# Transformer block: sparse attention, retention heads, output projection and feed-forward layer

A Trainium2 kernel in Tile, and a series of changes to it. Each change is traced through the code, then its result is given.

The projection products are made of three float32r matmuls per operand pair, because each operand is stored, as in `split`, as a rounded part from ScalarE and a remainder from VectorE. The start phase normalises x into `Hh` and `Hl`, `groups` forms the key, value and query projections from seven block products per group, and a `Driver` then steps through the remaining projections while a `Side` object interleaves the attention and retention units between their matmuls. Weights arrive by DMA into rotating tiles, projections and bias rows pass through DRAM tiles such as `pd`, `vd` and `rd`, and sums are kept in PSUM banks. Under `tc.manual_schedule()` the order of the code matters for slots: tiles of one tag share `bufs` slots, and a slot passes on when every access of its earlier tile is done. Waits between engines come from the recorded reads and writes of each tile.

## The inputs

The reference program's inputs, by name, type and shape:

~~~text
x: float32 [1, 512, 2048]
norm_mix_pre: float32 [1, 2048]
w_in: float32 [1, 2048, 6680]
cmp_pe_k: float32 [1, 32, 128]
cmp_w1_k: float32 [1, 4096, 128]
cmp_b1_k: float32 [1, 128]
cmp_w2_k: float32 [1, 128, 128]
cmp_pe_v: float32 [1, 32, 128]
cmp_w1_v: float32 [1, 4096, 128]
cmp_b1_v: float32 [1, 128]
cmp_w2_v: float32 [1, 128, 128]
t5_bias: float32 [32, 8]
w_out: float32 [1, 2048, 2048]
norm_mix_post: float32 [1, 2048]
norm_mlp_pre: float32 [1, 2048]
w_up: float32 [1, 2048, 8192]
w_down: float32 [1, 8192, 2048]
norm_mlp_post: float32 [1, 2048]
~~~

## The kernel

This version passes the check below. Parts that the changes do not touch are left out, as marked.

~~~python
from collections import deque
from contextlib import ExitStack
import numpy as np
import concourse.bass as bass
import concourse.tile as tile
from concourse import mybir
from concourse._compat import with_exitstack
F32 = mybir.dt.float32
F32R = mybir.dt.float32r
AF = mybir.ActivationFunctionType
ALU = mybir.AluOpType
AX = mybir.AxisListType.X
P = 128
S = 512
NT = S // P
DM = 2048
KT = DM // P
DFF = 4 * DM
HA, NG, DK = 8, 2, 128
HR, DR = 4, 256
NCMP, STRIDE, CBLK = 31, 16, 32
NEG = -1e30
EPS = 1e-6
KC = 2
NSLAB = KT // KC
RD = 640
LAST = 384
OFF_KV = HA * DK
OFF_GATE = OFF_KV + 6 * NG * DK
OFF_QR = OFF_GATE + 3 * HA
OFF_KR = OFF_QR + HR * DR
OFF_VR = OFF_KR + HR * DR
OFF_GR = OFF_VR + HR * DR
# ... lines 34 to 53 left out
class Side:
    def __init__(self):
        self.units, self.a, self.b = [], 0, 0
        self.ga = self.gb = None
    def add(self, a, b, ready=lambda: True, ready_b=lambda: True):
        self.units.append((a, b, ready, ready_b))
    def first(self):
        while self.a < len(self.units) and self.a <= self.b + 1:
            if self.ga is None:
                if not self.units[self.a][2]():
                    return False
                self.ga = self.units[self.a][0]()
            if next(self.ga, "end") != "end":
                return True
            self.ga, self.a = None, self.a + 1
        return False
    def second(self):
        while self.b < self.a:
            if self.gb is None:
                if not self.units[self.b][3]():
                    return False
                self.gb = self.units[self.b][1]()
            if next(self.gb, "end") != "end":
                return True
            self.gb, self.b = None, self.b + 1
        return False
    def step(self):
        b = self.second()
        return self.first() or b
    def drain(self, units=None, firsts=0):
        while self.b < (len(self.units) if units is None else units) or self.a < firsts:
            at = self.a + self.b
            assert self.step() or self.a + self.b > at
@with_exitstack
def block_kernel(ctx: ExitStack, tc: tile.TileContext, x, norm_mix_pre, w_in, cmp_pe_k, cmp_w1_k, cmp_b1_k,
# ... lines 89 to 93 left out
    PS = bass.MemoryType.PSUM
    ctx.enter_context(tc.manual_schedule())
    keep = ctx.enter_context(tc.tile_pool(name="keep", bufs=1))
    wctx = ExitStack()
    wr = wctx.enter_context(tc.tile_pool(name="wr", bufs=3, side="right"))
    dram = ctx.enter_context(tc.tile_pool(name="dram", bufs=1, space=bass.MemoryType.DRAM))
    mmctx, pctx = ExitStack(), ExitStack()
    mm = mmctx.enter_context(tc.tile_pool(name="mm", bufs=4, space=PS))
    pp = pctx.enter_context(tc.tile_pool(name="pp", bufs=1, space=PS, side="right"))
    misc = keep.tile([P, P + 1 + NT], F32, name="misc")
# ... lines 104 to 106 left out
    Hh = keep.tile([P, KT, S], F32R, name="Hh")
    Hl = keep.tile([P, KT, S], F32R, name="Hl")
    g3T = keep.tile([P, KT], F32, name="g3T")
    keep.tile([P, 8], F32, name="gap_h")
    mixd = dram.tile([DM, S], F32, name="mixd")
    ud = dram.tile([7, DFF // 512, P, 512], F32, name="ud")
    def split(hi, lo, src):
        nc.scalar.copy(hi, src)
        nc.vector.tensor_sub(lo, src, hi.bitcast(F32))
    def rows_of(t):
        return slice(t * P, (t + 1) * P)
    def wide(g, c0, n):
        return bass.AP(tensor=g.tensor, offset=g.offset + c0, ap=[[0, P], [1, n]])
    def mm3(ps, ah, al, bh, bl, first, last, more=False):
        nc.tensor.matmul(ps, ah, bh, start=first, stop=False, skip_group_check=more)
        nc.tensor.matmul(ps, ah, bl, start=False, stop=False, skip_group_check=more)
        nc.tensor.matmul(ps, al, bh, start=False, stop=last, skip_group_check=more)
    def inv_root(dst, ss, tmp, n, scale):
        nc.vector.tensor_scalar(tmp, ss, scale, EPS, op0=ALU.mult, op1=ALU.add)
        nc.gpsimd.tensor_tensor(dst, tmp, mhalf[:, :n], op=ALU.pow)
    def bank(tag, bufs=1):
        return pp.tile([P, S], F32, name=tag, tag=tag, bufs=bufs)
    class Slab:
        def __init__(self, w, row, cols, pool, scale=None):
            self.w, self.row, self.cols, self.pool, self.scale = w, row, cols, pool, scale
        def fetch(self, raw=None):
            self.raw = wr.tile([P, KC, S], F32, name="raw") if raw is None else raw
            n = 0
            for c0, c in self.cols:
                nc.sync.dma_start(self.raw[:, :, n:n + c], self.w[self.row:self.row + KC * P, c0:c0 + c].rearrange(
                    "(k p) n -> p k n", p=P))
                n += c
        def load(self):
            if not hasattr(self, "raw"):
                self.fetch()
            raw, n = self.raw, sum(c for _, c in self.cols)
            pool, width = self.pool()
            if pool is wp:
                hi, lo = (pool.tile([P, SL + 64], F32R, name=name)[:, :SL].rearrange("p (k n) -> p k n", k=KC)
                          for name in ("whi", "wlo"))
            else:
                hi, lo = (pool.tile([P, KC, width], F32R, name=name) for name in ("whi", "wlo"))
            o = 48 if n <= width - 48 else 0
            hi, lo = self.hi, self.lo = hi[:, :, o:o + n], lo[:, :, o:o + n]
            if self.scale is None:
                split(self.hi, self.lo, raw[:, :, :n])
                return
            for kk in range(KC):
                k = self.row // P + kk
                g = self.scale[:, k:k + 1]
                nc.scalar.activation(hi[:, kk, :n], raw[:, kk, :n], AF.Copy, scale=g)
                nc.vector.scalar_tensor_tensor(lo[:, kk, :n], raw[:, kk, :n], g, hi[:, kk, :n].bitcast(F32),
                                               op0=ALU.mult, op1=ALU.subtract)
    def slabs_of(w, cols, pool, row0=0, n=NSLAB, scale=None):
        return [Slab(w, row0 + s * KC * P, cols, pool, scale) for s in range(n)]
    def feat_major(slabs, nf, done, pool=None, before=None):
        ps = []
        def step(s):
            def work():
                if before:
                    before(s)
                if s == 0:
                    ps.extend((pool or mm).tile([P, S], F32, name="mm") for _ in range(nf))
                sb = slabs[s]
                for f in range(nf):
                    for kk in range(KC):
                        k = s * KC + kk
                        mm3(ps[f], sb.hi[:, kk, rows_of(f)], sb.lo[:, kk, rows_of(f)], Hh[:, k, :], Hl[:, k, :],
                            k == 0, k == len(slabs) * KC - 1)
                    if s == len(slabs) - 1:
                        done(f, ps[f])
                    yield
            return work
        return [([slabs[s]], step(s)) for s in range(len(slabs))]
    def tok_major(slabs, width, done, pool=None, A=None, before=None):
        ah, al = A or (Hh, Hl)
        ps = []
        def step(s):
            def work():
                if before:
                    before(s)
                if s == 0:
                    ps.extend((pool or mm).tile([P, S], F32, name="mm") for _ in range(NT))
                sb = slabs[s]
                for t in range(NT):
                    for kk in range(KC):
                        k = s * KC + kk
                        mm3(ps[t][:, :width], ah[:, k, rows_of(t)], al[:, k, rows_of(t)], sb.hi[:, kk, :],
                            sb.lo[:, kk, :], k == 0, k == len(slabs) * KC - 1)
                    if s == len(slabs) - 1:
                        done(t, ps[t])
                    yield
            return work
        return [([slabs[s]], step(s)) for s in range(len(slabs))]
    def tok_outer(slabs, width, done, pool=None, A=None):
        ah, al = A or (Hh, Hl)
        def step(t):
            def work():
                ps = (pool or mm).tile([P, S], F32, name="mm")
                for s, sb in enumerate(slabs):
                    for kk in range(KC):
                        k = s * KC + kk
                        mm3(ps[:, :width], ah[:, k, rows_of(t)], al[:, k, rows_of(t)], sb.hi[:, kk, :],
                            sb.lo[:, kk, :], k == 0, k == len(slabs) * KC - 1)
                    if s == len(slabs) - 1:
                        done(t, ps)
                    yield
            return work
        return [(slabs if t == 0 else [], step(t)) for t in range(NT)]
    ADD = (None, None, (11, 12), (12, 22), (11, 22), None, (11, 21))
    SPLIT = (11, 21, 11, 12, 11, 22, 11)
    ORDER = (0, 2, 1, 4, 3, 5, 6)
    SL = 1024
# ... lines 220 to 225 left out
    def halved(r):
        return [r[:, :SL], r[:, SL:]]
    class Feed:
# ... lines 229 to 252 left out
        def load(self, most=99):
            while most and self.loads and self.free and self.loads[0][-1] <= self.n // 2 + self.ahead:
                most -= 1
                g, q, h, source, _ = self.loads.pop(0)
                r = self.R[g, q, h] = self.free.pop(0)
                src = source(q)
                k = src.shape[1] // 2
                nc.sync.dma_start(r.rearrange("p (k n) -> p k n", k=k), src[:, h * k:(h + 1) * k])
# ... lines 261 to 272 left out
        def advance(self):
            self.load()
            if self.n == 2 * len(self.phases):
                self.low()
                return
            i, s = divmod(self.n, 2)
            g, prod, _ = self.phases[i]
            if ADD[prod] and not self.by_dma(i):
                to, by = (self.R[g, q, s] for q in ADD[prod])
                nc.vector.tensor_add(to, to, by)
            src = self.R[g, SPLIT[prod], s]
            o = self.place(g, prod, s)
            hi = self.pool.tile([P, self.room], F32R, name="whi")[:, o:o + SL]
            lo = self.pool.tile([P, self.room], F32R, name="wlo")[:, o:o + SL]
            nc.scalar.copy(hi, src)
            self.low()
            self.held = hi, lo, src, i, s
            self.n += 1
            if (prod, s) in ((2, 1), (3, 0)):
                for j in range(i, min(i + 5, len(self.phases))):
                    if self.phases[j][:2] == (g, 3 if s else 6) and self.by_dma(j):
                        self.late_sum(j)
# ... lines 295 to 304 left out
        def add(self, slabs, work):
            self.todo.append((self.at + slabs, work))
        def step(self):
            self.at += 1
            due = [w for n, w in self.todo if n <= self.at]
            self.todo = [(n, w) for n, w in self.todo if n > self.at]
            for w in due:
                w()
    side = Side()
    class Driver:
        def __init__(self):
            self.steps, self.at = [], 0
        def run(self, upto=None, ahead=2, pump=None):
            upto = len(self.steps) if upto is None else upto
            while self.at < upto:
                need, work = self.steps[self.at]
                for sb in need:
                    self.load(sb)
                self.ahead(ahead)
                self.at += 1
                for c, _ in enumerate(work()):
                    if pump:
                        pump(c)
        def load(self, sb):
            if not hasattr(sb, "hi"):
                sb.load()
# ... lines 331 to 339 left out
    gw = wctx.enter_context(tc.tile_pool(name="gapw", bufs=1, side="right"))
    gat = gw.tile([P, NT * 3 * HA + 48], F32, name="gat")[:, :NT * 3 * HA].rearrange("p (t h) -> p t h", t=NT)
    wp = wctx.enter_context(tc.tile_pool(name="wp", bufs=3, side="right"))
    pool_a = lambda: (wp, S)
    actx, rctx, ictx, xctx = ExitStack(), ExitStack(), ExitStack(), ExitStack()
    xp = xctx.enter_context(tc.tile_pool(name="start", bufs=1))
    def x_load(t, q):
        if q == 0:
            xts[t] = xp.tile([P, DM], F32, name="xt", tag="P", bufs=2)
# ... lines 349 to 351 left out
    ones = xp.tile([1, P], F32, name="ones")
    nc.vector.memset(ones, 1.0)
    nc.vector.memset(mhalf, -0.5)
    warm = keep.tile([P, NT], F32, name="warm")
    nc.scalar.activation(warm, mhalf, AF.Exp)
    g1 = xp.tile([1, DM], F32, name="g1", tag="P", bufs=2)
# ... lines 358 to 361 left out
    gb = xp.tile([P, DM], F32, name="gb", tag="big")
    def gain(q):
        c = slice(q * 512, (q + 1) * 512)
        ps = mm.tile([P, S], F32, name="mm")
        nc.tensor.matmul(ps, ones, g1[:, c], start=True, stop=True)
        return lambda: nc.vector.tensor_copy(gb[:, c], ps)
# ... lines 368 to 373 left out
    def x_square(t, q):
        if q == 0:
            hx[t] = xp.tile([P, DM if t % 2 else NG * 32 + DM], F32, name="h", tag="qT" if t % 2 else "kT")
            sx[t] = xp.tile([P, 8], F32, name="st", bufs=2)
# ... lines 378 to 385 left out
    vd = dram.tile([2, P, NT, 2, NG * DK], F32R, name="vd")
    def v_done(b, vst):
        def done(t, ps):
            g = gat[:, t, :]
            if b == 0:
                nc.scalar.activation(g, ps[:, NG * DK:NG * DK + 3 * HA], AF.Exp, scale=-1.0)
            v = vst().rearrange("p (a n) -> p a n", a=2)
            split(v[:, 0, :], v[:, 1, :], ps[:, :NG * DK])
            nc.gpsimd.dma_start(vd[:, :, t, b, :].rearrange("a p n -> p a n"), v)
            if b == 0:
                nc.vector.tensor_scalar_add(g, g, 1.0)
                nc.vector.reciprocal(g, g)
                if t == 0:
                    gc = g.rearrange("p (h b) -> p h b", b=3)[:, :, 0]
                    nc.vector.tensor_scalar_mul(gc, gc, rowok)
        return done
    ectx = ExitStack()
    ep = ectx.enter_context(tc.tile_pool(name="early", bufs=NSLAB, reuse_waits="tile"))
    v0 = slabs_of(w_in, [(OFF_KV + 768, NG * DK), (OFF_GATE, 3 * HA)], lambda: (ep, NG * DK + 3 * HA))
    first = tok_outer(v0, NG * DK + 3 * HA, v_done(0, lambda: xp.tile([P, S], F32R, name='vst')))
    v1 = slabs_of(w_in, [(OFF_KV + 1280, 256)], pool_a)
    gains = [gain(q) for q in range(2)]
    v0[0].fetch()
    v0[1].fetch()
    for q in (2, 3):
        c = slice(q * 512, (q + 1) * 512)
        nc.sync.dma_start(gb[:, c], wide(norm_mix_pre, q * 512, 512))
    v0[2].fetch()
    x_load(1, 0)
    x_load(1, 1)
    for i in range(3, NSLAB):
        v0[i].fetch(wp.tile([P, SL + 64], F32, name="raw", tag="whi" if i % 2 else "wlo")[:, :SL].rearrange(
# ... lines 418 to 431 left out
    for n in range(4 * NT):
# ... lines 433 to 452 left out
        if n == 3:
            v1[0].fetch()
            v1[1].fetch()
        if n == 8:
            v1[2].fetch()
        if n in (7, 11):
            v1[n // 11].load()
        next(products, None)
        next(products, None)
        if q == 0:
            products = first[t][1]()
    for _ in products:
        pass
    ectx.close()
    xctx.close()
    ip = ictx.enter_context(tc.tile_pool(name="groups", bufs=1, reuse_waits="tile"))
    ip.tile([P, 32], F32, name="gap_i")
    sv = [ip.tile([P, 8, 2 * P], F32R, name=f"sv{i}") for i in range(8)]
    more = [ip.tile([P, SL], F32, name=f"half{i}") for i in range(5)]
    INC = [(OFF_KV, OFF_KV + 256), (OFF_KV + 512, OFF_KV + 1024), (0, 256), (512, 768)]
    G_KV, G_K, G_Q0, G_Q1 = range(4)
    pd = dram.tile([len(INC), 2, P, SL], F32, name="pd")
    def in_source(n):
        def source(q):
            h, c0 = q // 10 - 1, INC[n][q % 10 - 1]
            return w_in[h * 1024:(h + 1) * 1024, c0:c0 + 256].rearrange("(k p) n -> p k n", p=P)
        return source
    iearly = [(0, 0), (1, 0), (0, 1), (1, 1), (2, 0), (0, 2), (2, 1)]
    iphases = [((n, p) if p < 2 else n, p, in_source(n)) for n, p in iearly]
    iphases += [(n, p, in_source(n)) for n in range(len(INC)) for p in ORDER if (n, p) not in iearly]
    def in_place(g, p, s):
        return 56 if isinstance(g, int) and p == 6 and s else 16
    ifeed = Feed(iphases, more, 3, [], wp, in_place)
    ilater = Later()
    IA = [tuple(H[:, 0:8, 0:256] for H in (Hh, Hl)), tuple(H[:, 8:16, 0:256] for H in (Hh, Hl)),
          (sv[0], sv[1]), (sv[2], sv[3]), (sv[4], sv[5]), (sv[6], sv[7]),
          tuple(H[:, 8:16, 256:512] for H in (Hh, Hl))]
    def in_sums():
# ... lines 491 to 517 left out
        vs = [ip.tile([P, SL], F32, name="db", bufs=2).rearrange("p (k n) -> p k n", k=4) for _ in range(2)]
# ... lines 519 to 523 left out
    def in_done(n, p, ps):
        z = istate.setdefault(n, {})
        ps = ps.rearrange("p (f n) -> p f n", f=2)
        def part(i, j):
            return z[j].rearrange("p (f n) -> p f n", f=2)[:, :, i * 256:(i + 1) * 256]
        def store(j):
            nc.scalar.dma_start(pd[n, j], z[j])
        if p == 0:
            z[0] = ip.tile([P, SL], F32, name="da", bufs=3)
            nc.scalar.copy(part(1, 0), ps)
        elif p == 1:
            nc.scalar.copy(part(0, 0), ps)
        elif p == 2:
            z[1] = ip.tile([P, SL], F32, name="db", bufs=2)
            nc.scalar.copy(part(0, 1), ps)
        elif p == 4:
            nc.vector.tensor_add(part(1, 0), ps, part(1, 0))
            ilater.add(1, lambda: nc.vector.tensor_sub(part(0, 1), part(0, 1), part(1, 0)))
        elif p == 3:
            nc.vector.tensor_sub(part(1, 1), part(0, 1), ps)
        elif p == 5:
            nc.vector.tensor_add(part(0, 1), ps, part(0, 1))
            ilater.add(2, lambda: store(1))
        else:
            nc.vector.tensor_add(part(1, 0), ps, part(1, 0))
            ilater.add(2, lambda: store(0))
    def groups():
        sets = []
        for i, (g, p, _) in enumerate(iphases):
            n = g if isinstance(g, int) else g[0]
            more = p in (1, 6)
            if more:
                ps = held_in.pop((n, p))
            else:
                ps = mm.tile([P, S], F32, name="mm")
                if p in (0, 3):
                    held_in[n, {0: 1, 3: 6}[p]] = ps
            for s in range(2):
                hi, lo = ifeed.slab()
                if s == 0 and sets:
                    in_done(*sets.pop())
                ilater.step()
                hi, lo = (v.rearrange("p (k n) -> p k n", k=4) for v in (hi, lo))
                xh, xl = IA[p]
                for f in range(2):
                    for kk in range(4):
                        k = 4 * s + kk
                        o = ps[:, f * 256:(f + 1) * 256]
                        start, last = k == 0 and not f and not more, k == 7 and f == 1
                        mm3(o, hi[:, kk, rows_of(f)], lo[:, kk, rows_of(f)], xh[:, k, :], xl[:, k, :], start, last,
                            more)
                    yield
            sets.append((n, p, ps))
        yield
        in_done(*sets.pop())
        for _ in range(3):
            ilater.step()
    drv.steps += tok_major(v1, 256, v_done(1, lambda: ip.tile([P, SL], F32R, name="vst", tag="da", bufs=3)[:, :S]))
    work = in_sums()
    sums = lambda c: next(work, None) if c % 2 else None
    drv.run(2, pump=sums)
    drv.run(3, pump=sums)
    ifeed.load(4)
    drv.run(len(drv.steps) - 2, pump=sums)
    raws = [wr.tile([P, KC, S], F32, name="raw").rearrange("p k n -> p (k n)") for _ in range(3)]
    ifeed.free += raws
    for _ in range(3):
        ifeed.advance()
    drv.run(pump=sums)
    next_up = slabs_of(w_in, [(OFF_QR, DR), (OFF_KR, DR)], pool_a)
    for n, _ in enumerate(groups()):
        if n % 2:
            next(work, None)
        if raws and not ifeed.loads and all(any(r is f for f in ifeed.free) for r in raws):
            for i in range(3):
                next_up[i].fetch()
            raws = []
        if ifeed.at == 2 * len(iphases) and not hasattr(next_up[0], "hi"):
            next_up[0].load()
    assert not raws
    ictx.close()
    ap = actx.enter_context(tc.tile_pool(name="att", bufs=1, reuse_waits="tile"))
    rp = rctx.enter_context(tc.tile_pool(name="ret", bufs=1, side="right", reuse_waits="tile"))
    hot = ap.tile([33, 640], F32, name="hot", tag="P", bufs=2)
    nc.gpsimd.dma_start(hot, c_hot)
    tbl = ap.tile([33, HA], F32, name="tbl")
    nc.vector.memset(tbl[32:33, :], NEG)
    nc.gpsimd.dma_start(tbl[0:32, :], t5_bias)
    g3r = ap.tile([KT, P], F32, name="g3r")
    nc.gpsimd.dma_start(g3r, norm_mlp_pre.rearrange("o (k p) -> (o k) p", p=P))
    rot = rp.tile([P, 2, S], F32, name="rot")
    nc.gpsimd.dma_start(rot, c_rot)
    RB = 16
    rd = dram.tile([HA, RB, RD], F32, name="rd")
    def bias_table():
        rsb = ap.tile([HA, 640], F32, name="rsb", tag="P", bufs=2)
        for c0, n in ((0, 512), (512, 128)):
            ps = bank("S")
            nc.tensor.matmul(ps[:HA, :n], tbl, hot[:, c0:c0 + n], start=True, stop=True)
            nc.vector.tensor_copy(rsb[:, c0:c0 + n], ps[:HA, :n])
            yield
        nc.gpsimd.dma_start(rd, rsb[:, None, :].to_broadcast([HA, RB, RD]))
        pt = bank("PT", 2)
        nc.tensor.transpose(pt[:, :KT], g3r, ident[:KT, :KT])
        nc.vector.tensor_copy(g3T, pt[:, :KT])
        yield
    def nothing():
        return iter(())
    KV = {}
    kT = ap.tile([P, NG * 32 + DM], F32, name="kT")
# ... lines 634 to 636 left out
    vch = ap.tile([NCMP, NG * DK], F32R, name="vch")
    vcl = ap.tile([NCMP, NG * DK], F32R, name="vcl")
    def kv_load():
        for j in range(2):
            KV[j] = ap.tile([P, NG * S + CBLK], F32, name="KV", tag="P", bufs=2)
            nc.gpsimd.dma_start(KV[j][:, :NG * S], pd[G_KV, j])
    def compress(i):
        pe, w1, b1, w2 = ((cmp_pe_k, cmp_w1_k, cmp_b1_k, cmp_w2_k), (cmp_pe_v, cmp_w1_v, cmp_b1_v, cmp_w2_v))[i]
        if not i:
            kv_load()
        kv = KV[i]
        pes = ap.tile([P, S], F32, name="pes", tag="ph", bufs=2)[:CBLK, :DK]
        nc.sync.dma_start(pes, pe[0])
        b1s = ap.tile([DK, 2], F32, name="b1s")
        nc.sync.dma_start(b1s[:, 0:1], b1.rearrange("o n -> n o"))
        w2s = ap.tile([P, S], F32, name="w2s", tag="pl", bufs=2)[:DK, :DK]
        nc.sync.dma_start(w2s, w2[0])
        w1s = [ap.tile([P, 16, DK], F32, name="w1s", tag=("qT", "big")[c]) for c in range(2)]
        for c in range(2):
            nc.sync.dma_start(w1s[c], w1[0][c * 16 * P:(c + 1) * 16 * P, :].rearrange("(l p) n -> p l n", p=P))
            yield
            yield
        pt = bank("PT", 2)
        nc.tensor.transpose(pt[:, :CBLK], pes, ident[:CBLK, :CBLK])
        nc.scalar.copy(kv[:, NG * S:], pt[:, :CBLK])
        yield
        hid = bank("oT")
        for l in range(CBLK):
            nc.tensor.matmul(hid[:65, :DK], kv[:, l:l + STRIDE * 64 + 1:STRIDE], w1s[l // 16][:, l % 16, :],
                             start=l == 0, stop=l == CBLK - 1)
            if l % 8 == 7:
                yield
        hs = ap.tile([P, S], F32, name="hs", tag="ph", bufs=2)[:65, :DK]
        nc.scalar.copy(hs, hid[:65, :DK])
        yield
        pt = bank("PT", 2)
        nc.tensor.transpose(pt[:, :65], hs, ident[:65, :65])
        nc.vector.tensor_add(b1s[:, 1:2], b1s[:, 0:1], pt[:, 64:65])
        z = ap.tile([P, S], F32, name="z", tag="pl", bufs=2)[:DK, :252].rearrange("p (a n) -> p a n", a=4)
        nc.vector.tensor_scalar_add(z[:, 0, :], pt[:, :63], b1s[:, 1:2])
        nc.vector.tensor_mul(z[:, 1, :], z[:, 0, :], z[:, 0, :])
        nc.vector.tensor_scalar(z[:, 1, :], z[:, 1, :], 0.044715, 1.0, op0=ALU.mult, op1=ALU.add)
        nc.vector.tensor_mul(z[:, 1, :], z[:, 1, :], z[:, 0, :])
        nc.scalar.activation(z[:, 2, :], z[:, 1, :], AF.Exp, scale=-2.0 * float(np.sqrt(2.0 / np.pi)))
        yield
        nc.vector.tensor_scalar_add(z[:, 2, :], z[:, 2, :], 1.0)
        nc.vector.reciprocal(z[:, 2, :], z[:, 2, :])
        nc.vector.tensor_mul(z[:, 3, :], z[:, 0, :], z[:, 2, :])
        yield
        o = bank("PT", 2)
        if i == 0:
            nc.tensor.matmul(o[:, :63], w2s, z[:, 3, :], start=True, stop=True)
            for g in range(NG):
                nc.vector.tensor_copy(kS[:, g, :NCMP], o[:, g * 32:g * 32 + NCMP])
        else:
            for g in range(NG):
                nc.tensor.matmul(o[:NCMP, g * DK:(g + 1) * DK], z[:, 3, g * 32:g * 32 + NCMP], w2s,
                                 start=True, stop=True)
            split(vch, vcl, o[:NCMP, :NG * DK])
        yield
    QT, BT = {}, {}
    Vh = ap.tile([P, NT, 2, NG * DK], F32R, name="Vh")
    Vl = ap.tile([P, NT, 2, NG * DK], F32R, name="Vl")
    def k_load():
        nc.gpsimd.dma_start(kS[:, :, 32:], pd[G_K, 0].rearrange("p (g n) -> p g n", g=NG))
        nc.gpsimd.dma_start(kW, pd[G_K, 1].rearrange("p (g n) -> p g n", g=NG))
    def v_load():
        for a, v in enumerate((Vh, Vl)):
            nc.gpsimd.dma_start(v.rearrange("p t b n -> p (t b n)"), vd[a].rearrange("p t b n -> p (t b n)"))
    def q_load(g):
        QT[g] = ap.tile([P, 4, S], F32, name="qT", tag="qT")
        for j in range(2):
            nc.gpsimd.dma_start(QT[g][:, 2 * j:2 * j + 2, :].rearrange("p f n -> p (f n)"), pd[(G_Q0, G_Q1)[g], j])
    scale = DK ** -0.5
    def load_bias(g):
        BT[g] = ap.tile([P, 4, S], F32, name="BT", tag="big")
        for p in range(0, P, RB):
            nc.gpsimd.dma_start(BT[g][p:p + RB], bass.AP(
                tensor=rd.tensor, offset=rd.offset + g * 4 * RB * RD + P - 1 - p,
                ap=[[RD - 1, RB], [RB * RD, 4], [1, S]]))
    def nsa_unit(g, i, pr):
        L = (i + 1) * P
        nv = 7 + 8 * i
        qs = rows_of(i)
        gs = slice(g * DK, (g + 1) * DK)
        own = {}
        def scores():
            Pt = ap.tile([P, 4, S], F32, name="Pt", tag="P", bufs=2)
            Pc = ap.tile([P, 2, 32], F32, name="Pc", bufs=2)
            st = ap.tile([P, 18], F32, name="nst", bufs=2)
            own.update(Pt=Pt, Pc=Pc)
            negm, sums, sc = (st[:, 6 * a:6 * a + 6] for a in range(3))
            c0 = 415 - 128 * i
            def compressed(hh, src):
                nc.vector.scalar_tensor_tensor(Pc[:, hh, :nv], src, scale,
                                               BT[g][:, 2 * pr + hh, c0:c0 + 16 * (nv - 1) + 1:16],
                                               op0=ALU.mult, op1=ALU.add)
            def score(b, hh):
# ... lines 735 to 737 left out
                k = kW[:, g, :L] if b else kS[:, g, 32 - c:32 + L]
                nc.tensor.matmul(sps[:, :c + L], QT[g][:, h, qs], k, start=True, stop=True)
                nc.vector.scalar_tensor_tensor(Pt[:, 2 * b + hh, :L], sps[:, c:c + L], scale, BT[g][:, h, S - L:],
                                               op0=ALU.mult, op1=ALU.add)
                if c:
                    compressed(hh, sps[:, :nv])
            if i == NT - 1:
                cps = bank("S")
                for hh in range(2):
                    nc.tensor.matmul(cps[:, hh * 32:hh * 32 + nv], QT[g][:, 2 * pr + hh, qs], kS[:, g, :nv],
                                     start=True, stop=True)
                for hh in range(2):
                    compressed(hh, cps[:, hh * 32:hh * 32 + nv])
                yield
            for b in range(2):
                for hh in range(2):
                    score(b, hh)
                    if b and hh == 0:
                        nc.vector.tensor_reduce(negm[:, 0:2], Pc[:, :, :nv], axis=AX, op=ALU.max, negate=True)
                        nc.vector.tensor_reduce(negm[:, 2:4], Pt[:, 0:2, :L], axis=AX, op=ALU.max, negate=True)
                    if b == 0 or hh == 0:
                        yield
            if g == 0 and i == NT - 1 and pr == 1:
                load_bias(1)
                q_load(1)
            nc.vector.tensor_reduce(negm[:, 4:6], Pt[:, 2:4, :L], axis=AX, op=ALU.max, negate=True)
            yield
            for e in range(6):
                dst = Pc[:, e, :nv] if e < 2 else Pt[:, e - 2, :L]
                nc.scalar.activation(dst, dst, AF.Exp, bias=negm[:, e:e + 1], scale=1.0, accum_out=sums[:, e:e + 1])
            yield
            def scaled():
                nc.vector.reciprocal(sums, sums)
                h0 = 3 * (4 * g + 2 * pr)
                nc.vector.tensor_mul(sc.rearrange("p (b h) -> p b h", h=2), sums.rearrange("p (b h) -> p b h", h=2),
                                     gat[:, i, h0:h0 + 6].rearrange("p (h b) -> p b h", b=3))
                for e in (2, 3, 4, 5, 0, 1):
                    dst = Pc[:, e, :nv] if e < 2 else Pt[:, e - 2, :L]
                    nc.vector.tensor_scalar_mul(dst, dst, sc[:, e:e + 1])
            own["scaled"] = scaled
        def mix():
            Pt, Pc = own["Pt"], own["Pc"]
            own["scaled"]()
            yield
            oT = bank("oT")
            held = {}
            for j in range(i + 4):
# ... lines 785 to 793 left out
                if j <= i + 1:
                    pt = bank("PT", 2)
                    ph = ap.tile([P, 512], F32R, name="ph", bufs=2)
                    pl = ap.tile([P, 512], F32R, name="pl", bufs=2)
# ... lines 798 to 807 left out
            os_ = ap.tile([P, 2, P], F32, name="os")
# ... lines 809 to 812 left out
    RT = {}
    def qk_done(h):
        def done(f, ps):
            if f == 0:
                RT["qk", h] = rp.tile([P, 4, S], F32, name="QK")
            nc.scalar.copy(RT["qk", h][:, f, :], ps)
        return done
    def vg_done(h):
        def done(t, ps):
            if t == 0:
                RT["v", h] = rp.tile([P, NT, DR], F32, name="vr")
                RT["g", h] = rp.tile([P, NT, DR], F32, name="gr")
            nc.scalar.copy(RT["v", h][:, t, :], ps[:, :DR])
            nc.scalar.copy(RT["g", h][:, t, :], ps[:, DR:])
        return done
    AT0 = [0, 512, 896, 1152]
    def ret_unit(h):
        def scores():
            QK = RT["qk", h]
            for f in (0, 2):
                x1, x2 = QK[:, f, :], QK[:, f + 1, :]
                t1 = rp.tile([P, S], F32, name="rt", bufs=2)
                t2 = rp.tile([P, S], F32, name="rt", bufs=2)
# ... lines 836 to 844 left out
            dec = rp.tile([P, S], F32, name="dec")
            nc.gpsimd.dma_start(dec, c_dec[:, h, :])
            AT = rp.tile([P, 1280], F32, name="AT")
# ... lines 848 to 856 left out
        def outs():
            AT, vr, gr = RT["a", h], RT["v", h], RT["g", h]
            def gate(i):
                e = rp.tile([P, DR], F32, name="sg")
# ... lines 861 to 864 left out
            def place(i, n):
# ... lines 866 to 872 left out
                os_ = rp.tile([P, 2, P], F32, name="ros")
# ... lines 874 to 879 left out
            for i in range(NT):
# ... lines 881 to 884 left out
                st = rp.tile([P, 16], F32, name="rst", bufs=2)
# ... lines 886 to 888 left out
                n = rp.tile([P, DR], F32, name="rn", bufs=2)
                nc.vector.tensor_scalar(n, o[:, :DR], st[:, 6:7], st[:, 9:10], op0=ALU.subtract, op1=ALU.mult)
                nc.vector.tensor_mul(n, n, gr[:, i, :])
                if held is not None:
                    place(*held)
                yield
# ... lines 895 to 901 left out
        return scores, outs
    def proj(cols, done, tok=False):
        sl = next_up if cols[0][0] == OFF_QR else slabs_of(w_in, cols, pool_a)
        n = sum(c for _, c in cols)
        drv.steps += tok_major(sl, n, done) if tok else feat_major(sl, n // P, done)
    for h in range(HR):
        proj([(OFF_QR + h * DR, DR), (OFF_KR + h * DR, DR)], qk_done(h))
        proj([(OFF_VR + h * DR, DR), (OFF_GR + h * DR, DR)], vg_done(h), tok=True)
    B = NSLAB
    two = lambda c: side.step() if c % 2 else None
    three = lambda c: side.step() if c else None
    every = lambda c: side.step()
    after = lambda n: (lambda: drv.at > n * B)
    def loads():
        load_bias(0)
        q_load(0)
        for _ in range(6):
            yield
    side.add(bias_table, nothing)
    side.add(lambda: compress(0), nothing)
    side.add(lambda: compress(1), nothing)
    side.add(loads, nothing)
    for u in range(8):
        if u == 4:
            side.add(*ret_unit(0), after(2), after(3))
        side.add(*nsa_unit(0, u // 2, u % 2))
    side.add(*ret_unit(1), after(4), after(5))
    for u in range(8):
        if u == 4:
            side.add(*ret_unit(2), after(6), after(7))
        side.add(*nsa_unit(1, u // 2, u % 2))
    side.add(*ret_unit(3), after(8))
    k_load()
    v_load()
    for blocks, units, firsts, pump in ((2, 0, 0, every), (3, 0, 0, three), (4, 8, 9, three), (5, 9, 0, three),
                                        (6, 13, 14, three), (7, 14, 0, three), (8, 23, 23, every)):
        drv.run(blocks * B - 1, pump=pump)
        side.drain(units, firsts)
        drv.run(blocks * B, pump=pump)
    actx.close()
    fp = ctx.enter_context(tc.tile_pool(name="ffn", bufs=1, reuse_waits="tile"))
    Y = fp.tile([P, NT, DM], F32, name="Y")
    st = [fp.tile([P, 16], F32, name=f"st{t}") for t in range(NT)]
    mx = ExitStack()
    mxp = mx.enter_context(tc.tile_pool(name="mix", bufs=3, reuse_waits="tile"))
    def mix_fetch(s):
        raw = mxp.tile([P, KC, S], F32, name="mraw")
        nc.scalar.dma_start(raw, mixd[s * KC * P:(s + 1) * KC * P, :].rearrange("(k p) n -> p k n", p=P))
        return raw
    def mix_load(s):
        split(Hh[:, s * KC:(s + 1) * KC, :], Hl[:, s * KC:(s + 1) * KC, :], mraw[s])
    def mix_done(n, c0, width):
        def done(t, ps):
            if t == 0:
                done.g = fp.tile([P, 416], F32, name="g2", tag="g")
                nc.gpsimd.dma_start(done.g[:, :width], wide(norm_mix_post, c0, width))
            jk = fp.tile([P, S], F32, name="jk", tag="jk")
            nc.scalar.activation(jk[:, :width], ps[:, :width], AF.Square, accum_out=st[t][:, n:n + 1])
            nc.vector.tensor_mul(Y[:, t, c0:c0 + width], ps[:, :width], done.g[:, :width])
        return done
    NB = 4
    WB = (DM - LAST) // NB
    for n in range(NB):
        drv.steps += tok_major(slabs_of(w_out, [(n * WB, WB)], pool_a), WB, mix_done(n, n * WB, WB))
    mraw = {s: mix_fetch(s) for s in range(3)}
    for s in range(NSLAB):
        drv.run(8 * B + s + 1, pump=lambda c: side.first() if c % 2 else None)
        if s:
            mix_load(s - 1)
            if s + 2 < NSLAB - 1:
                mraw[s + 2] = mix_fetch(s + 2)
    mx.close()
    drv.run(10 * B - 1, pump=lambda c: side.second() if c % 2 else None)
    side.drain()
    drv.run(12 * B)
    rctx.close()
    pctx.close()
    mctx, rsctx = ctx, ExitStack()
    mp = mctx.enter_context(tc.tile_pool(name="mid", bufs=1, reuse_waits="tile"))
    gr = rsctx.enter_context(tc.tile_pool(name="gapr", bufs=1))
    gr.tile([P, 40], F32, name="gap_r")
    rs = rsctx.enter_context(tc.tile_pool(name="res", bufs=NSLAB, reuse_waits="tile"))
    pool_r = lambda: (rs, LAST)
    wend = slabs_of(w_out, [(NB * WB, LAST)], pool_r)
    for s in range(NSLAB):
        wend[s].load()
        drv.run(12 * B + s + 1)
    wctx.close()
    ptp = ctx.enter_context(tc.tile_pool(name="ptp", bufs=2, space=PS, side="right"))
    pr0 = ctx.enter_context(tc.tile_pool(name="pr0", bufs=1, space=PS, side="right"))
    rw = ctx.enter_context(tc.tile_pool(name="raws", bufs=1, side="right", reuse_waits="tile"))
    low1, xrow, low0 = (rw.tile([P, 2048], F32, name=n) for n in ("low1", "xrow", "low0"))
    hp = ctx.enter_context(tc.tile_pool(name="hilo", bufs=3, side="right", reuse_waits="tile"))
    xh = mp.tile([P, 2048], F32, name="xh")
# ... lines 996 to 1000 left out
    def x_fetch(t, q):
        if t < NT:
            nc.sync.dma_start(xt[q], x[rows_of(t), q * 512:(q + 1) * 512])
    def x1_chain(t):
        s = st[t]
# ... lines 1006 to 1008 left out
        for q in range(4):
# ... lines 1010 to 1012 left out
            jk = fp.tile([P, S], F32, name="jk", tag="jk")
# ... lines 1014 to 1021 left out
    def x1_out(t):
# ... lines 1023 to 1034 left out
        for q in range(4):
            pt = ptp.tile([P, S], F32, name="PT")
# ... lines 1037 to 1071 left out
    ends = tok_outer(wend, LAST, mix_done(NB, NB * WB, LAST))
    def beside(mainly, every, work):
        work = iter(work)
        for c, _ in enumerate(mainly):
# ... lines 1076 to 1084 left out
    NBLK = DFF // 512
    def up_source(b):
        def source(q):
            h, j = q // 10 - 1, q % 10 - 1
            return w_up[h * 1024:(h + 1) * 1024, j * 4096 + b * 256:j * 4096 + (b + 1) * 256].rearrange(
                "(k p) n -> p k n", p=P)
        return source
    NPRO = 4
# ... lines 1093 to 1098 left out
    NCH = 8
    def dn_source(c, nb):
        def source(q):
            h, j = q // 10 - 1, q % 10 - 1
            r0, c0 = h * 4096 + c * 512, nb * 1024 + j * 512
            return w_down[r0:r0 + 512, c0:c0 + 512].rearrange("(k p) n -> p k n", p=P)
# ... lines 1105 to 1110 left out
    class Banks:
# ... lines 1112 to 1116 left out
        def take(self, g, p):
# ... lines 1118 to 1123 left out
            ps = pool.tile([P, 2, S], F32, name="prod")
# ... lines 1125 to 1133 left out
    def keep_u(k, b, v):
        nc.scalar.dma_start(ud[k, b], v)
    def up_done(b, p, ps):
# ... lines 1137 to 1142 left out
        if p == 0:
            z["p0"] = fp.tile([P, S], F32, name="p0", tag="jk") if b == NPRO else tmp.take()
# ... lines 1145 to 1185 left out
        else:
            z["x"] = z["v"]
            nc.vector.tensor_add(v2(z["x"]), ps, v2(z["u"]))
            hidden(None, z["x"])
            def sums():
                s1, s3, s2, s4 = z["u"], z["x"], tmp.take(), tmp.take()
                nc.vector.tensor_sub(s1, z["x"], z["c22"])
# ... lines 1193 to 1237 left out
    sxp = sctx.enter_context(tc.tile_pool(name="sums", bufs=1, reuse_waits="tile"))
    banks.free += [ctx.enter_context(tc.tile_pool(name=f"pr{i}", bufs=1, space=PS)) for i in (1, 2)]
    sxv = [sxp.tile([P, 8, 2 * P], F32R, name=f"sx{i}") for i in range(2)]
    prctx = ExitStack()
    prp = prctx.enter_context(tc.tile_pool(name="prim", bufs=1, reuse_waits="tile"))
    feed.lent = [prp.tile([P, SL], F32, name=f"pre{i}") for i in range(6)]
    feed.free = feed.lent + feed.free
    XA = [tuple(H[:, 0:8, 0:256] for H in (Hh, Hl)), tuple(H[:, 8:16, 0:256] for H in (Hh, Hl)),
          tuple(H[:, 0:8, 256:512] for H in (Hh, Hl)), (sxv[0], sxv[1]), None, None,
          tuple(H[:, 8:16, 256:512] for H in (Hh, Hl))]
    def rest_of_sums():
        assert not any(r is o for r in feed.R.values() for o in feed.lent)
        prctx.close()
        sxq = sctx.enter_context(tc.tile_pool(name="sums2", bufs=1, reuse_waits="tile"))
        v = [sxq.tile([P, 8, 2 * P], F32R, name=f"sx{i}") for i in range(2, 6)]
# ... lines 1253 to 1287 left out
    def cols(nb, j):
        return slice(nb * 1024 + j * 512, nb * 1024 + (j + 1) * 512)
# ... lines 1290 to 1297 left out
    def square(nb, q, t, v):
        jk = fp.tile([P, S], F32, name="jk", tag="jk")
# ... lines 1300 to 1313 left out
    def row(t, nb):
        return pairs[nb][t // 2].rearrange("p (j t n) -> p j t n", j=2, t=2)[:, :, t % 2, :]
    def wide2(v):
        return v.rearrange("p (j n) -> p j n", j=2)
# ... lines 1318 to 1431 left out
    accp = ctx.enter_context(tc.tile_pool(name="acc", bufs=1, reuse_waits="tile"))
    pairs = [[accp.tile([P, 2 * SL], F32, name=f"two{i}") for i in range(2)],
             [xh, accp.tile([P, 2 * SL], F32, name="two2")]]
    E = []
    for nb in range(2):
        e = {p: accp.tile([P, SL], F32, name=f"acc{nb}{p}") for p in (0, 3, 4)}
# ... lines 1438 to 1442 left out
_INS = ['x', 'norm_mix_pre', 'w_in', 'cmp_pe_k', 'cmp_w1_k', 'cmp_b1_k', 'cmp_w2_k', 'cmp_pe_v', 'cmp_w1_v',
        'cmp_b1_v', 'cmp_w2_v', 't5_bias', 'w_out', 'norm_mix_post', 'norm_mlp_pre', 'w_up', 'w_down',
        'norm_mlp_post']
def kernel(**inputs):
# ... lines 1447 to 1451 left out
    for name, a in given.items():
        a = np.ascontiguousarray(a)
        arrays[f"in_{name}"] = a
        args.append(nc.dram_tensor(f"in_{name}", a.shape, mybir.dt.from_np(a.dtype), kind="ExternalInput").ap())
    args.append(nc.dram_tensor("out_0", (1, S, DM), F32, kind="ExternalOutput").ap())
# ... lines 1457 to 1461 left out
~~~

## The check

Each version is built for the chip and then run in the instruction-level simulator with its race detector on. The run must end, and the outputs must be finite and agree with the reference within bounds. A version can fail by a data race (a PSUM bank conflict among them), a semaphore race, a deadlock, NaN or inf, wrong values, a read of memory that it has not written, or a refusal by the build. The simulator fills memory that was never written with NaN and refuses most reads of bytes that still belong to an earlier tile. Tile gives a tile its slot at its first write; tiles of one tag take their slots in the order in which the code first writes them, while other ready work may be reordered; a deadlock over slots is found when the kernel is built.

## Change 1, to the kernel above

~~~diff
--- before.py
+++ after.py
@@ -578,7 +578,13 @@
         in_done(*sets.pop())
         for _ in range(3):
             ilater.step()
-    drv.steps += tok_major(v1, 256, v_done(1, lambda: ip.tile([P, SL], F32R, name="vst", tag="da", bufs=3)[:, :S]))
+    vsts = []
+    def vst():
+        if not vsts:
+            v = ip.tile([P, SL], F32R, name="vst", tag="da", bufs=3)
+            vsts.extend((v[:, :S], v[:, S:]))
+        return vsts.pop(0)
+    drv.steps += tok_major(v1, 256, v_done(1, vst))
     work = in_sums()
     sums = lambda c: next(work, None) if c % 2 else None
     drv.run(2, pump=sums)
@@ -589,10 +595,11 @@
     ifeed.free += raws
     for _ in range(3):
         ifeed.advance()
-    drv.run(pump=sums)
+    drv.run(len(drv.steps) - 1, pump=sums)
+    drv.run()
     next_up = slabs_of(w_in, [(OFF_QR, DR), (OFF_KR, DR)], pool_a)
     for n, _ in enumerate(groups()):
-        if n % 2:
+        if n % 2 or n % 8 == 0:
             next(work, None)
         if raws and not ifeed.loads and all(any(r is f for f in ifeed.free) for r in raws):
             for i in range(3):
~~~

The change lets two token tiles share the halves of one vst tile in tag "da", runs the last v1 step without pumping in_sums, and adds pulls of in_sums at every eighth step of groups. Two things are to be checked: whether in_sums writes each sv tile before groups reads it through IA, and whether both halves of a vst tile are stored before its "da" slot is reused.

`v1` has `NSLAB` = 8 steps of four yields, and `sums` pulls `in_sums` at odd c, two per step. With the last step unpumped, 14 pulls precede `groups`, against 16 in the version it starts from. `groups` yields four times per phase; odd n still pull, and n = 0, 8, 16 add one each, so the deficit is closed at n = 8.

The first five phases of `iearly` have p of 0 or 1 and read `Hh` and `Hl`. The first sv read is `(0, 2)`, traced after n = 19: 14 + 10 + 3 = 27 pulls against 26. The first `z[1]` takes a "db" slot after n = 23, behind 29 pulls against 28. The count does not fall behind from there, and the kernel above passes with its own count, so every sv write precedes its read.

`vst` hands out `v[:, :S]` and `v[:, S:]`, 512 columns each, or 256 high and 256 low. Four token tiles fill two `vst` tiles. With `bufs=3`, the first `z[0]` takes the third slot and the second `z[0]` waits for a vst tile's release, which needs all four split writes and both gpsimd stores finished.

Verdict: it passes the check.

Result: the version passed the check.

## Change 2, on top of change 1

~~~diff
--- before.py
+++ after.py
@@ -404,6 +404,22 @@
     v0 = slabs_of(w_in, [(OFF_KV + 768, NG * DK), (OFF_GATE, 3 * HA)], lambda: (ep, NG * DK + 3 * HA))
     first = tok_outer(v0, NG * DK + 3 * HA, v_done(0, lambda: xp.tile([P, S], F32R, name='vst')))
     v1 = slabs_of(w_in, [(OFF_KV + 1280, 256)], pool_a)
+    hot = xp.tile([33, 640], F32, name="hot")
+    tbl = xp.tile([33, HA], F32, name="tbl")
+    nc.vector.memset(tbl[32:33, :], NEG)
+    g3r = xp.tile([KT, P], F32, name="g3r")
+    RB = 16
+    rd = dram.tile([HA, RB, RD], F32, name="rd")
+    def bias_table():
+        rsb = xp.tile([HA, 640], F32, name="rsb")
+        for c0, n, b in ((0, 512, "S"), (512, 128, "oT")):
+            ps = bank(b)
+            nc.tensor.matmul(ps[:HA, :n], tbl, hot[:, c0:c0 + n], start=True, stop=True)
+            nc.vector.tensor_copy(rsb[:, c0:c0 + n], ps[:HA, :n])
+        nc.gpsimd.dma_start(rd, rsb[:, None, :].to_broadcast([HA, RB, RD]))
+        pt = bank("PT", 2)
+        nc.tensor.transpose(pt[:, :KT], g3r, ident[:KT, :KT])
+        nc.vector.tensor_copy(g3T, pt[:, :KT])
     gains = [gain(q) for q in range(2)]
     v0[0].fetch()
     v0[1].fetch()
@@ -455,6 +471,10 @@
             v1[1].fetch()
         if n == 8:
             v1[2].fetch()
+        if n == 9:
+            for dst, src in ((hot, c_hot), (tbl[0:32, :], t5_bias),
+                             (g3r, norm_mlp_pre.rearrange("o (k p) -> (o k) p", p=P))):
+                nc.gpsimd.dma_start(dst, src)
         if n in (7, 11):
             v1[n // 11].load()
         next(products, None)
@@ -463,6 +483,7 @@
             products = first[t][1]()
     for _ in products:
         pass
+    bias_table()
     ectx.close()
     xctx.close()
     ip = ictx.enter_context(tc.tile_pool(name="groups", bufs=1, reuse_waits="tile"))
@@ -611,29 +632,8 @@
     ictx.close()
     ap = actx.enter_context(tc.tile_pool(name="att", bufs=1, reuse_waits="tile"))
     rp = rctx.enter_context(tc.tile_pool(name="ret", bufs=1, side="right", reuse_waits="tile"))
-    hot = ap.tile([33, 640], F32, name="hot", tag="P", bufs=2)
-    nc.gpsimd.dma_start(hot, c_hot)
-    tbl = ap.tile([33, HA], F32, name="tbl")
-    nc.vector.memset(tbl[32:33, :], NEG)
-    nc.gpsimd.dma_start(tbl[0:32, :], t5_bias)
-    g3r = ap.tile([KT, P], F32, name="g3r")
-    nc.gpsimd.dma_start(g3r, norm_mlp_pre.rearrange("o (k p) -> (o k) p", p=P))
     rot = rp.tile([P, 2, S], F32, name="rot")
     nc.gpsimd.dma_start(rot, c_rot)
-    RB = 16
-    rd = dram.tile([HA, RB, RD], F32, name="rd")
-    def bias_table():
-        rsb = ap.tile([HA, 640], F32, name="rsb", tag="P", bufs=2)
-        for c0, n in ((0, 512), (512, 128)):
-            ps = bank("S")
-            nc.tensor.matmul(ps[:HA, :n], tbl, hot[:, c0:c0 + n], start=True, stop=True)
-            nc.vector.tensor_copy(rsb[:, c0:c0 + n], ps[:HA, :n])
-            yield
-        nc.gpsimd.dma_start(rd, rsb[:, None, :].to_broadcast([HA, RB, RD]))
-        pt = bank("PT", 2)
-        nc.tensor.transpose(pt[:, :KT], g3r, ident[:KT, :KT])
-        nc.vector.tensor_copy(g3T, pt[:, :KT])
-        yield
     def nothing():
         return iter(())
     KV = {}
@@ -647,22 +647,24 @@
         for j in range(2):
             KV[j] = ap.tile([P, NG * S + CBLK], F32, name="KV", tag="P", bufs=2)
             nc.gpsimd.dma_start(KV[j][:, :NG * S], pd[G_KV, j])
-    def compress(i):
+    CP = {}
+    def compress_load(i):
         pe, w1, b1, w2 = ((cmp_pe_k, cmp_w1_k, cmp_b1_k, cmp_w2_k), (cmp_pe_v, cmp_w1_v, cmp_b1_v, cmp_w2_v))[i]
-        if not i:
-            kv_load()
-        kv = KV[i]
         pes = ap.tile([P, S], F32, name="pes", tag="ph", bufs=2)[:CBLK, :DK]
-        nc.sync.dma_start(pes, pe[0])
-        b1s = ap.tile([DK, 2], F32, name="b1s")
-        nc.sync.dma_start(b1s[:, 0:1], b1.rearrange("o n -> n o"))
+        nc.gpsimd.dma_start(pes, pe[0])
+        b1s = ap.tile([DK, 2], F32, name="b1s", bufs=2)
+        nc.gpsimd.dma_start(b1s[:, 0:1], b1.rearrange("o n -> n o"))
         w2s = ap.tile([P, S], F32, name="w2s", tag="pl", bufs=2)[:DK, :DK]
-        nc.sync.dma_start(w2s, w2[0])
+        nc.gpsimd.dma_start(w2s, w2[0])
         w1s = [ap.tile([P, 16, DK], F32, name="w1s", tag=("qT", "big")[c]) for c in range(2)]
         for c in range(2):
-            nc.sync.dma_start(w1s[c], w1[0][c * 16 * P:(c + 1) * 16 * P, :].rearrange("(l p) n -> p l n", p=P))
+            nc.gpsimd.dma_start(w1s[c], w1[0][c * 16 * P:(c + 1) * 16 * P, :].rearrange("(l p) n -> p l n", p=P))
+        CP[i] = pes, b1s, w2s, w1s
+    def compress(i):
+        for _ in range(2 if i else 5):
             yield
-            yield
+        kv = KV[i]
+        pes, b1s, w2s, w1s = CP[i]
         pt = bank("PT", 2)
         nc.tensor.transpose(pt[:, :CBLK], pes, ident[:CBLK, :CBLK])
         nc.scalar.copy(kv[:, NG * S:], pt[:, :CBLK])
@@ -671,10 +673,14 @@
         for l in range(CBLK):
             nc.tensor.matmul(hid[:65, :DK], kv[:, l:l + STRIDE * 64 + 1:STRIDE], w1s[l // 16][:, l % 16, :],
                              start=l == 0, stop=l == CBLK - 1)
-            if l % 8 == 7:
+            if l % 8 == 7 and l < CBLK - 1:
                 yield
         hs = ap.tile([P, S], F32, name="hs", tag="ph", bufs=2)[:65, :DK]
         nc.scalar.copy(hs, hid[:65, :DK])
+        if not i:
+            compress_load(1)
+        else:
+            v_load()
         yield
         pt = bank("PT", 2)
         nc.tensor.transpose(pt[:, :65], hs, ident[:65, :65])
@@ -920,11 +926,11 @@
     every = lambda c: side.step()
     after = lambda n: (lambda: drv.at > n * B)
     def loads():
+        k_load()
         load_bias(0)
         q_load(0)
         for _ in range(6):
             yield
-    side.add(bias_table, nothing)
     side.add(lambda: compress(0), nothing)
     side.add(lambda: compress(1), nothing)
     side.add(loads, nothing)
@@ -938,10 +944,10 @@
             side.add(*ret_unit(2), after(6), after(7))
         side.add(*nsa_unit(1, u // 2, u % 2))
     side.add(*ret_unit(3), after(8))
-    k_load()
-    v_load()
-    for blocks, units, firsts, pump in ((2, 0, 0, every), (3, 0, 0, three), (4, 8, 9, three), (5, 9, 0, three),
-                                        (6, 13, 14, three), (7, 14, 0, three), (8, 23, 23, every)):
+    kv_load()
+    compress_load(0)
+    for blocks, units, firsts, pump in ((2, 0, 0, every), (3, 0, 0, three), (4, 7, 8, three), (5, 8, 0, three),
+                                        (6, 12, 13, three), (7, 13, 0, three), (8, 22, 22, every)):
         drv.run(blocks * B - 1, pump=pump)
         side.drain(units, firsts)
         drv.run(blocks * B, pump=pump)
~~~

The change runs bias_table inside the start phase, splits compress_load from compress with its loads on the gpsimd queue, and moves the k, v and KV loads. Two things are to be checked: whether z can take a "pl" slot without waiting on a w2s whose last read needs z, and whether hot, tbl and g3r are filled before bias_table reads them.

Tag "pl" has `bufs=2`. The code first writes its tiles in this order: `w2s` of `compress_load(0)`, called before the projection loop; `w2s` of `compress_load(1)`, called inside `compress(0)` right after `nc.scalar.copy(hs, hid[:65, :DK])`; then `z` of `compress(0)`. The two `w2s` tiles fill both slots, so `z` is the third tile and needs one back.

The first `w2s` is last read by `nc.tensor.matmul(o[:, :63], w2s, z[:, 3, :], start=True, stop=True)`, which needs `z`. The second is read only in `compress(1)`, which `Side.first` starts after `compress(0)` has ended. So `z` waits for a slot, the slot waits for that matmul, and the matmul waits for `z`. Behind the circle, the second load's `w1s` keeps "big", and `BT` in `load_bias` cannot get it.

`tbl[32:33, :]` is filled by the memset; `hot`, `tbl[0:32, :]` and `g3r` are loaded at n == 9 of 16 passes, ahead of `bias_table()` after the loop. That place holds, but the kernel deadlocks over "pl".

Verdict: it deadlocks.

Result: the version deadlocked.

~~~text
DeadlockException: Deadlock detected!
Tile raw_2992 (needed by I-2993, InstDMACopy from kernel.py::136) is waiting for a slot of tag 'raw' (without tag= or offset=, a tile's tag is its name) of pool 'wr' (bufs=3); all of that tag's slots are held by raw_2824, raw_2862, raw_2930.
Tile z_2809 (needed by I-2810, InstTensorScalarPtr from kernel.py::689) is waiting for a slot of tag 'pl' of pool 'att' (bufs=2); all of that tag's slots are held by w2s_2660, w2s_2794.
Tile BT_2980 (needed by I-2981, InstDMACopy from kernel.py::727) is waiting for a slot of tag 'big' of pool 'att' (bufs=1); all of that tag's slots are held by w1s_2797.
If the tiles on a line above must be live at the same time, raise bufs= for their tag or give some of them another tag.
  line 1470, in kernel: with tile.TileContext(nc) as tc:
~~~

## Change 3, on top of change 1

~~~diff
--- before.py
+++ after.py
@@ -404,6 +404,22 @@
     v0 = slabs_of(w_in, [(OFF_KV + 768, NG * DK), (OFF_GATE, 3 * HA)], lambda: (ep, NG * DK + 3 * HA))
     first = tok_outer(v0, NG * DK + 3 * HA, v_done(0, lambda: xp.tile([P, S], F32R, name='vst')))
     v1 = slabs_of(w_in, [(OFF_KV + 1280, 256)], pool_a)
+    hot = xp.tile([33, 640], F32, name="hot")
+    tbl = xp.tile([33, HA], F32, name="tbl")
+    nc.vector.memset(tbl[32:33, :], NEG)
+    g3r = xp.tile([KT, P], F32, name="g3r")
+    RB = 16
+    rd = dram.tile([HA, RB, RD], F32, name="rd")
+    def bias_table():
+        rsb = xp.tile([HA, 640], F32, name="rsb")
+        for c0, n, b in ((0, 512, "S"), (512, 128, "oT")):
+            ps = bank(b)
+            nc.tensor.matmul(ps[:HA, :n], tbl, hot[:, c0:c0 + n], start=True, stop=True)
+            nc.vector.tensor_copy(rsb[:, c0:c0 + n], ps[:HA, :n])
+        nc.gpsimd.dma_start(rd, rsb[:, None, :].to_broadcast([HA, RB, RD]))
+        pt = bank("PT", 2)
+        nc.tensor.transpose(pt[:, :KT], g3r, ident[:KT, :KT])
+        nc.vector.tensor_copy(g3T, pt[:, :KT])
     gains = [gain(q) for q in range(2)]
     v0[0].fetch()
     v0[1].fetch()
@@ -455,6 +471,10 @@
             v1[1].fetch()
         if n == 8:
             v1[2].fetch()
+        if n == 9:
+            for dst, src in ((hot, c_hot), (tbl[0:32, :], t5_bias),
+                             (g3r, norm_mlp_pre.rearrange("o (k p) -> (o k) p", p=P))):
+                nc.gpsimd.dma_start(dst, src)
         if n in (7, 11):
             v1[n // 11].load()
         next(products, None)
@@ -463,6 +483,7 @@
             products = first[t][1]()
     for _ in products:
         pass
+    bias_table()
     ectx.close()
     xctx.close()
     ip = ictx.enter_context(tc.tile_pool(name="groups", bufs=1, reuse_waits="tile"))
@@ -611,29 +632,8 @@
     ictx.close()
     ap = actx.enter_context(tc.tile_pool(name="att", bufs=1, reuse_waits="tile"))
     rp = rctx.enter_context(tc.tile_pool(name="ret", bufs=1, side="right", reuse_waits="tile"))
-    hot = ap.tile([33, 640], F32, name="hot", tag="P", bufs=2)
-    nc.gpsimd.dma_start(hot, c_hot)
-    tbl = ap.tile([33, HA], F32, name="tbl")
-    nc.vector.memset(tbl[32:33, :], NEG)
-    nc.gpsimd.dma_start(tbl[0:32, :], t5_bias)
-    g3r = ap.tile([KT, P], F32, name="g3r")
-    nc.gpsimd.dma_start(g3r, norm_mlp_pre.rearrange("o (k p) -> (o k) p", p=P))
     rot = rp.tile([P, 2, S], F32, name="rot")
     nc.gpsimd.dma_start(rot, c_rot)
-    RB = 16
-    rd = dram.tile([HA, RB, RD], F32, name="rd")
-    def bias_table():
-        rsb = ap.tile([HA, 640], F32, name="rsb", tag="P", bufs=2)
-        for c0, n in ((0, 512), (512, 128)):
-            ps = bank("S")
-            nc.tensor.matmul(ps[:HA, :n], tbl, hot[:, c0:c0 + n], start=True, stop=True)
-            nc.vector.tensor_copy(rsb[:, c0:c0 + n], ps[:HA, :n])
-            yield
-        nc.gpsimd.dma_start(rd, rsb[:, None, :].to_broadcast([HA, RB, RD]))
-        pt = bank("PT", 2)
-        nc.tensor.transpose(pt[:, :KT], g3r, ident[:KT, :KT])
-        nc.vector.tensor_copy(g3T, pt[:, :KT])
-        yield
     def nothing():
         return iter(())
     KV = {}
@@ -647,22 +647,24 @@
         for j in range(2):
             KV[j] = ap.tile([P, NG * S + CBLK], F32, name="KV", tag="P", bufs=2)
             nc.gpsimd.dma_start(KV[j][:, :NG * S], pd[G_KV, j])
-    def compress(i):
+    CP = {}
+    def compress_load(i):
         pe, w1, b1, w2 = ((cmp_pe_k, cmp_w1_k, cmp_b1_k, cmp_w2_k), (cmp_pe_v, cmp_w1_v, cmp_b1_v, cmp_w2_v))[i]
-        if not i:
-            kv_load()
-        kv = KV[i]
         pes = ap.tile([P, S], F32, name="pes", tag="ph", bufs=2)[:CBLK, :DK]
-        nc.sync.dma_start(pes, pe[0])
-        b1s = ap.tile([DK, 2], F32, name="b1s")
-        nc.sync.dma_start(b1s[:, 0:1], b1.rearrange("o n -> n o"))
+        nc.gpsimd.dma_start(pes, pe[0])
+        b1s = ap.tile([DK, 2], F32, name="b1s", bufs=2)
+        nc.gpsimd.dma_start(b1s[:, 0:1], b1.rearrange("o n -> n o"))
         w2s = ap.tile([P, S], F32, name="w2s", tag="pl", bufs=2)[:DK, :DK]
-        nc.sync.dma_start(w2s, w2[0])
+        nc.gpsimd.dma_start(w2s, w2[0])
         w1s = [ap.tile([P, 16, DK], F32, name="w1s", tag=("qT", "big")[c]) for c in range(2)]
         for c in range(2):
-            nc.sync.dma_start(w1s[c], w1[0][c * 16 * P:(c + 1) * 16 * P, :].rearrange("(l p) n -> p l n", p=P))
+            nc.gpsimd.dma_start(w1s[c], w1[0][c * 16 * P:(c + 1) * 16 * P, :].rearrange("(l p) n -> p l n", p=P))
+        CP[i] = pes, b1s, w2s, w1s
+    def compress(i):
+        for _ in range(2 if i else 5):
             yield
-            yield
+        kv = KV[i]
+        pes, b1s, w2s, w1s = CP[i]
         pt = bank("PT", 2)
         nc.tensor.transpose(pt[:, :CBLK], pes, ident[:CBLK, :CBLK])
         nc.scalar.copy(kv[:, NG * S:], pt[:, :CBLK])
@@ -675,11 +677,15 @@
                 yield
         hs = ap.tile([P, S], F32, name="hs", tag="ph", bufs=2)[:65, :DK]
         nc.scalar.copy(hs, hid[:65, :DK])
+        if not i:
+            compress_load(1)
+        else:
+            v_load()
         yield
         pt = bank("PT", 2)
         nc.tensor.transpose(pt[:, :65], hs, ident[:65, :65])
         nc.vector.tensor_add(b1s[:, 1:2], b1s[:, 0:1], pt[:, 64:65])
-        z = ap.tile([P, S], F32, name="z", tag="pl", bufs=2)[:DK, :252].rearrange("p (a n) -> p a n", a=4)
+        z = ap.tile([P, S], F32, name="z", tag="ph", bufs=2)[:DK, :252].rearrange("p (a n) -> p a n", a=4)
         nc.vector.tensor_scalar_add(z[:, 0, :], pt[:, :63], b1s[:, 1:2])
         nc.vector.tensor_mul(z[:, 1, :], z[:, 0, :], z[:, 0, :])
         nc.vector.tensor_scalar(z[:, 1, :], z[:, 1, :], 0.044715, 1.0, op0=ALU.mult, op1=ALU.add)
@@ -920,11 +926,11 @@
     every = lambda c: side.step()
     after = lambda n: (lambda: drv.at > n * B)
     def loads():
+        k_load()
         load_bias(0)
         q_load(0)
         for _ in range(6):
             yield
-    side.add(bias_table, nothing)
     side.add(lambda: compress(0), nothing)
     side.add(lambda: compress(1), nothing)
     side.add(loads, nothing)
@@ -938,10 +944,10 @@
             side.add(*ret_unit(2), after(6), after(7))
         side.add(*nsa_unit(1, u // 2, u % 2))
     side.add(*ret_unit(3), after(8))
-    k_load()
-    v_load()
-    for blocks, units, firsts, pump in ((2, 0, 0, every), (3, 0, 0, three), (4, 8, 9, three), (5, 9, 0, three),
-                                        (6, 13, 14, three), (7, 14, 0, three), (8, 23, 23, every)):
+    kv_load()
+    compress_load(0)
+    for blocks, units, firsts, pump in ((2, 0, 0, every), (3, 0, 0, three), (4, 7, 8, three), (5, 8, 0, three),
+                                        (6, 12, 13, three), (7, 13, 0, three), (8, 22, 22, every)):
         drv.run(blocks * B - 1, pump=pump)
         side.drain(units, firsts)
         drv.run(blocks * B, pump=pump)
~~~

The change runs bias_table in the start phase, splits compress_load from compress, moves the k, v and KV loads, and puts z in tag "ph". Two things are to be checked: whether pes, hs and z can take the two "ph" slots in written order without a circular wait, and whether compress_load(1) refills the w1s slots "qT" and "big" only after compress(0) has read them.

Tag "ph" has two slots, and its tiles are first written in the order `pes`, `hs`, `pes`, `z`, `hs`, `z`: the first `pes` by `compress_load(0)`, the second by `compress_load(1)` just after the `hs` copy. The first `pes` and `hs` fill the slots. The second `pes` needs the first one's release, given by the transpose of `pes` ahead of the hid matmuls. The first `z` needs that of `hs`, given by `nc.tensor.transpose(pt[:, :65], hs, ident[:65, :65])`, traced before `z` is written. In `compress(1)`, `hs` follows the transpose of the second `pes`, and the first `z` was last read in `compress(0)`. Each release hangs on an earlier instruction, so no circle forms.

"qT" and "big" have one slot each. All 32 hid matmuls of `compress(0)`, 16 per `w1s` tile, are traced before `compress_load(1)`. The new `w1s` takes a slot when the old tile's 16 readers have finished, so its gpsimd load waits for them. `q_load(0)` and `load_bias(0)` sit in `loads`, which starts after `compress(1)` has ended.

Verdict: it passes the check.

Result: the version passed the check.

## Change 4, on top of change 3

~~~diff
--- before.py
+++ after.py
@@ -616,11 +616,10 @@
     ifeed.free += raws
     for _ in range(3):
         ifeed.advance()
-    drv.run(len(drv.steps) - 1, pump=sums)
-    drv.run()
+    drv.run(pump=sums)
     next_up = slabs_of(w_in, [(OFF_QR, DR), (OFF_KR, DR)], pool_a)
     for n, _ in enumerate(groups()):
-        if n % 2 or n % 8 == 0:
+        if n % 2:
             next(work, None)
         if raws and not ifeed.loads and all(any(r is f for f in ifeed.free) for r in raws):
             for i in range(3):
@@ -673,7 +672,7 @@
         for l in range(CBLK):
             nc.tensor.matmul(hid[:65, :DK], kv[:, l:l + STRIDE * 64 + 1:STRIDE], w1s[l // 16][:, l % 16, :],
                              start=l == 0, stop=l == CBLK - 1)
-            if l % 8 == 7:
+            if l % 8 == 7 and l < CBLK - 1:
                 yield
         hs = ap.tile([P, S], F32, name="hs", tag="ph", bufs=2)[:65, :DK]
         nc.scalar.copy(hs, hid[:65, :DK])
~~~

The change pumps in_sums through the last v1 step again, drops the extra pulls in groups, and removes the yield after the last hid matmul in compress. Two things are to be checked: whether in_sums writes each sv tile before groups reads it through IA, and whether compress_load(1) still reuses the w1s slots only after the last hid matmul.

With `drv.run(pump=sums)` all eight steps of `v1` pull `in_sums` twice, 16 pulls in all, and `if n % 2:` leaves two pulls per phase of four yields. The first sv read is phase `(0, 2)`, index 5, traced after n = 19 and so after 16 + 10 = 26 pulls. Its `z[1]` takes a "db" slot after n = 23, behind 28. The kernel above, stated to pass, has these two lines and these counts at every n, and `in_sums`, `IA`, `iphases` and `in_done` stand untouched by the diff. Each sv write and each last use of `vs` is therefore traced before the phase that depends on it, and the recorded accesses make the reader wait.

The removed yield followed l = 31. It handed control back to the caller of `side.step` and set no order among the instructions of `compress`. `nc.scalar.copy(hs, hid[:65, :DK])` reads the bank that matmul writes and waits for its completion. `compress_load(1)` comes after it in the code, and its `w1s` tiles need "qT" and "big", which pass on when l = 0 to 15 and l = 16 to 31 have been read.

Verdict: it passes the check.

Result: the version passed the check.

## Change 5, on top of change 3

~~~diff
--- before.py
+++ after.py
@@ -673,7 +673,7 @@
         for l in range(CBLK):
             nc.tensor.matmul(hid[:65, :DK], kv[:, l:l + STRIDE * 64 + 1:STRIDE], w1s[l // 16][:, l % 16, :],
                              start=l == 0, stop=l == CBLK - 1)
-            if l % 8 == 7:
+            if l % 8 == 7 and l < CBLK - 1:
                 yield
         hs = ap.tile([P, S], F32, name="hs", tag="ph", bufs=2)[:65, :DK]
         nc.scalar.copy(hs, hid[:65, :DK])
@@ -926,7 +926,6 @@
     every = lambda c: side.step()
     after = lambda n: (lambda: drv.at > n * B)
     def loads():
-        k_load()
         load_bias(0)
         q_load(0)
         for _ in range(6):
~~~

The change removes the k_load call from loads and the yield after the last hid matmul in compress. Two things are to be checked: whether kW and the columns of kS from 32 on are written before the nsa_unit scores read them, and whether the hs copy and compress_load(1) stay ordered behind the last hid matmul.

`kS` is 2 × 544 columns and `kW` 2 × 512, together the 2112 columns of `kT`. `compress(0)` writes `kS[:, g, :NCMP]`, columns 0 to 30. Columns from 32 on and all of `kW` are filled from `pd[G_K, 0]` and `pd[G_K, 1]` in `k_load`, whose only call, in the version it starts from, is the line taken out of `loads`.

After `loads`, `nsa_unit(0, 0, 0)` runs with L = 128, and its first score takes `kS[:, g, 32 - c:32 + L]`, so the matmul reads columns 0 to 159, those from 32 on included. `ap` opened after `ictx.close()`, on the side where `groups` stood. Its first tile is `kT`, 8448 bytes per partition; with both pools laid out in the order of the code, it covers the place of `gap_i` (128 bytes), of `sv0` (8192 bytes) and the first 128 bytes of `sv1`. The read meets bytes that still belong to `sv0` and is refused. A chip would multiply queries by stale sums.

The dropped yield set no order among the instructions of `compress`: the `hs` copy waits for the last hid matmul through `hid`, and `compress_load(1)` needs slots whose 32 readers are traced earlier.

Verdict: it reads memory that it has not written, or goes out of bounds.

Result: the version read memory that it had not written, or went out of bounds.

~~~text
RuntimeError: Attempt to read data for sbuf tensor kT_2646 (id: 229) accessed memory that's potentially conflicting with
  - sv0_613 (line 491, id: 66)
~~~
